# A change to a kernel

A Trainium2 kernel in raw Bass. Each change is traced through the code before it is run; then its result is given, and at the end why.

## The inputs

From the reference program:

~~~python
D_MODEL = 1024
BATCH = 1
SEQ = 256
DEPTH = 2
N_MEM = 256
ATT_GROUPS = ((128, 1), (512, 4), (2048, 16))
N_ATT_GROUPS = len(ATT_GROUPS)
ATT_HEADS = 4
ATT_HEAD_DIM = 128
ATT_WIDTH = ATT_HEADS * ATT_HEAD_DIM
Q_BLOCK = 128
HGRN_EXPAND = 128
HGRN_WIDTH = D_MODEL
HGRN_HEADS = HGRN_WIDTH // HGRN_EXPAND
HGRN_CHUNK = 64
D_FF = 2816
X_HEADS = 4
X_HEAD_DIM = D_MODEL // X_HEADS
ROPE_THETA = 10000.0
EPS = 1e-6
IN_SIZES = (N_ATT_GROUPS * ATT_WIDTH,) * 3 + (HGRN_WIDTH,) * 4 + (D_MODEL,) * 2
N_IN = sum(IN_SIZES)
HEAD_DIM = 64
D_MIX = D_MODEL
N_HEADS_A = 4
N_HEADS_B = 4
N_HEADS_C = D_MIX // HEAD_DIM - N_HEADS_A - N_HEADS_B
ROPE_DIM = HEAD_DIM // 4
ROPE_THETA_2 = 500000.0
MOBA_BLOCK = 256
MOBA_TOPK = 3
DSA_TOPK = 256
IDX_HEADS = 8
IDX_DIM = 64
N_MOD = 9
RMS_EPS = 1e-6
NEG = -1e30
D_IN = sum(SPLIT_SIZES)
_drawn_inputs = setup_inputs
def setup_inputs(seed=0):
    out = dict(first_inputs(seed))
    for name, value in second_inputs(seed + 1).items():
        if name != "x":
            out[name + "_2"] = value
    return out
def setup_inputs(seed=0):
    import zlib
    import numpy as np
    out = dict(_drawn_inputs(seed))
    spreads = {}
    factors = {'ffn1_norm': 3.086,
     'hgrn_head_norm': 4.608,
     'xattn_norm': 8.0,
     'mem_norm': 7.478,
     'ffn2_norm': 3.87,
     'qk_g_2': 8.0,
     'out_g_2': 4.01}
    for name, (base, spread) in spreads.items():
        noise = np.random.default_rng([zlib.crc32(name.encode()), seed]).standard_normal(out[name].shape)
        drawn = base * np.exp(spread * noise) if base else spread * noise
        out[name] = __import__('jax').numpy.asarray(drawn.astype(out[name].dtype))
    for name, factor in factors.items():
        out[name] = (out[name] * factor).astype(out[name].dtype)
    return out
~~~

## The kernel

This version passes the check below. Parts that the changes do not touch are left out, as marked.

~~~python
from contextlib import ExitStack
import numpy as np
import concourse.bass as bass
from concourse import mybir
F32 = mybir.dt.float32
F32R = mybir.dt.float32r
BF16 = mybir.dt.bfloat16
I32 = mybir.dt.int32
U8 = mybir.dt.uint8
ACT = mybir.ActivationFunctionType
ALU = mybir.AluOpType
AX = mybir.AxisListType
P = 128
# ... lines 14 to 17 left out
D_FF = 2816
# ... lines 19 to 29 left out
HIGHS = 3
# ... lines 31 to 47 left out
HD = 64
HA, HB, HC = 4, 4, 8
# ... lines 50 to 56 left out
FFN_C = 0
Z_QI = FFN_C + FFN_TILES
Z_KI = Z_QI + 2
Z_B = Z_KI + 1
Z_A = Z_B + 2
Z_V = Z_A + 2
Z_C = Z_V + 4
Z_O = Z_C + 4
FFN_D = Z_O + 4
# ... lines 66 to 68 left out
    at = l * TILES_1
    return [at + t for t in (FFN_A, MIX, M_F, M_Q, M_I, M_QK, M_OG, M_YB, M_YA, M_KV0, M_OUT, M_KV1, X_Q, X_V, X_O,
                             FFN_B)]
def tiles_2(l):
    at = DEPTH * TILES_1 + l * TILES_2
    return [at + t for t in (FFN_C, Z_QI, Z_V, Z_O, FFN_D)]
ONE_TOTAL = dict(
    pool_chain=12, merged_hi=2, mem_hi_ready=1, att_hi_ready=8, silu_done=24, hidden_step=44, prod_done=24,
    x_ready=16, sq_ready=16, ss_ready=4, rstd_ready=4, h_ready=16, evac_done=54, forget_ready=1, log_ready=1,
    cumsum_ready=1, decay_arg=8, decay_exp=8, e_ready=8, level_done=18, level_used=18, a_zeroed=1, rot_done=12,
    rot_scaled=12, rope_done=12, o_done=2, o_copied=2, o_ss=1, o_var=1, o_rstd=1, o_ready=1, scores_done=8,
    scores_read=12, max_ready=8, exp_ready=8, probs_ready=8, pt_done=8, pt_ready=8, pv_done=8, att_ready=8,
# ... lines 81 to 86 left out
TWO_TOTAL = dict(
    pool_chain=7, silu_done=24, hidden_step=44, prod_done=24, x_ready=12, sq_ready=12, ss_ready=3, rstd_ready=3,
    h_ready=12, evac_done=15, rot_done=7, rot_scaled=7, rope_done=7, o_done=8, o_sq=4, o_ss=4, o_var=4, o_rstd=4,
    o_ready=4, scores_done=8, scores_read=8, max_ready=8, exp_ready=8, probs_ready=8, pt_done=8, pt_ready=8,
# ... lines 91 to 124 left out
def program(nc, x_t, mem_t, pos, stream, ada, vec, con, lmask, out):
    with ExitStack() as ctx:
# ... lines 127 to 140 left out
        hq_at = (nc.sbuf_base + 31) // 32 * 32
# ... lines 142 to 144 left out
        hb = sb("hb", [P, KD, T])
# ... lines 146 to 152 left out
        def at(name, shape, offset, dt=F32):
            return nc.alloc_sbuf_tensor_at(name, shape, dt, offset=offset)
# ... lines 155 to 159 left out
        mem_hi = at("mem_hi", [P, KD, T], qk_at + KD * T * 4, F32R)
        mem_lo = at("mem_lo", [P, KD, T], qk_at + 2 * KD * T * 4, F32R)
        o_hi = at("o_hi", [P, KD, T], hq_at, F32R)
        o_lo = at("o_lo", [P, KD, T], hi_at, F32R)
# ... lines 164 to 170 stand in the diff
        con_sb = sb("con_sb", [P, C_W])
        vec_sb = sb("vec_sb", [P, VEC_W])
        lm = sb("lm", [P, LEVELS, P], U8)
        cos1 = sb("cos1", [P, T])
# ... lines 175 to 190 left out
        ps = ctx.enter_context(nc.psum_tensor("ps", [P, 8, 512], F32))
# ... lines 192 to 194 left out
        ident, ones = C(C_ID, P), C(C_ONE, P)
# ... lines 196 to 199 left out
        for name in (
            "dve_chain", "act_chain", "pool_chain", "w_hi_ready", "w_lo_ready", "merged_hi", "mem_hi_ready", "att_hi_ready", "silu_done", "hidden_step", "prod_done", "x_ready", "sq_ready",
            "ss_ready", "rstd_ready", "h_ready", "evac_done", "forget_ready", "log_ready",
            "cumsum_ready", "decay_arg", "decay_exp", "e_ready", "level_done", "level_used", "a_zeroed", "rot_done",
            "rot_scaled", "rope_done", "o_done", "o_sq", "o_copied", "o_ss", "o_var", "o_rstd", "o_ready", "scores_done",
            "scores_read", "max_ready", "exp_ready", "probs_ready", "pt_done", "pt_ready", "pv_done",
# ... lines 206 to 213 left out
        S = type("S", (), s)
# ... lines 215 to 220 left out
        def nth(which, count):
            return base.get(which.num, 0) + count
# ... lines 223 to 229 left out
        def low(dve, p):
            if p >= TILES:
                return
            dve.wait_ge(S.w_hi_ready, p + 1)
            nc.vector.tensor_tensor(ring_lo[:, p % RING, :], ring[:, p % RING, :],
                                    w_hi[:, p % HIGHS, :].bitcast(F32), ALU.subtract).then_inc(S.w_lo_ready, 1)
# ... lines 236 to 244 left out
        def project(pe, p, bank, src, inputs=None, ready=S.h_ready):
            pe.wait_ge(S.w_lo_ready, p + 1)
            for n in range(2):
                for k in range(KD):
                    if inputs is not None and n == 0 and k % 2 == 0:
                        pe.wait_ge(ready, nth(ready, inputs + k // 2 + 1))
                    mm = triple(ps[:, bank, n * T:(n + 1) * T], weights(p, k * T + n * P, k * T + (n + 1) * P),
                                both(src, k), k == 0, k == KD - 1)
            mm.then_inc(S.tile_done, 1)
        def project_tok(pe, p, bank, src):
            pe.wait_ge(S.w_lo_ready, p + 1)
            for t in range(2):
                for k in range(KD):
                    mm = triple(ps[:, bank, t * T:(t + 1) * T], both(src, k, t * P, (t + 1) * P),
# ... lines 259 to 265 left out
        h2 = (h_hi, h_lo)
# ... lines 267 to 308 left out
        def norm_dve(dve, chain, n, shift=None):
            def scaled(q):
                part = e_buf[1][:, 2 * q:2 * q + 2, :]
                nc.vector.tensor_tensor(part, part, rstd[:].unsqueeze(1).broadcast_to([P, 2, T]),
# ... lines 313 to 334 left out
        def ffn_pe(pe, p0, f, n, between=None):
            def gate_up(i, t, inputs=None):
                for which, done in ((0, S.silu_done), (1, S.prod_done)):
# ... lines 338 to 341 left out
                    for a in range(2):
                        for k in range(KD):
                            if inputs is not None and which == 0 and a == 0 and k % 2 == 0:
                                pe.wait_ge(S.h_ready, nth(S.h_ready, inputs + k // 2 + 1))
                            mm = triple(ps[:, 2 * which + i % 2, a * T:(a + 1) * T],
                                        weights(p0 + t + which, k * T + a * P, k * T + (a + 1) * P),
                                        both(h2, k), k == 0, k == KD - 1)
# ... lines 349 to 364 left out
            gate_up(0, 0, inputs=4 * n)
# ... lines 366 to 450 left out
        def residual(dve, ready, bank, scale, then=None):
            for b in range(4):
                ready(b)
                if isinstance(scale, float):
                    part = x[:, 2 * b:2 * b + 2, :].rearrange("p k t -> p (k t)")
                    nc.vector.scalar_tensor_tensor(out=part, in0=ps[:, bank + b, :], scalar=scale, in1=part,
# ... lines 457 to 489 left out
        def mem_pe(pe, which):
# ... lines 491 to 494 left out
            for k in range(KD):
                mm = nc.tensor.matmul(ps[:, 1, 0:T], ones, hb[:, k, :], start=(k == 0), stop=(k == KD - 1))
            mm.then_inc(S.mem_ss, 1)
        def mem_act(act):
            act.wait_ge(S.mem_loaded, 16)
            nc.scalar.activation(hb[:], mem[:], ACT.Square).then_inc(S.mem_sq, 1)
            act.wait_ge(S.lb_arg, 1)
            nc.scalar.activation(lb[:], lb[:], ACT.Exp).then_inc(S.lb_exp, 1)
        def tables_act(act):
# ... lines 504 to 508 left out
            nc.scalar.activation(sin1[0:HD, :], sin1[0:HD, :], ACT.Sin, scale=-1.0)
            nc.scalar.activation(sin1[HD:P, :], sin1[HD:P, :], ACT.Sin)
# ... lines 511 to 556 left out
        b_flat = hb[:].rearrange("p k t -> p (k t)")
# ... lines 558 to 564 left out
        def upper(part, half):
            return part.rearrange("p (g two c) -> p g two c", two=2, c=half)[:, :, 1, :]
        def one_pe(pe, l):
# ... lines 568 to 581 left out
            project(pe, MIX, 0, h2, inputs=4)
            for n in range(1, 12):
                if n >= 3:
                    pe.wait_ge(S.evac_done, nth(S.evac_done, n - 2))
                (project_tok if n >= 8 else project)(pe, MIX + n, n % 3, h2)
            def level(i):
# ... lines 588 to 590 left out
                for g in range(2):
                    if i >= 1:
                        pe.wait_ge(S.level_used, nth(S.level_used, 2 * (i - 1) + g + 1))
                    for hd in range(4 * g, 4 * g + 4):
                        j = hd % 4
                        if i == 0:
                            mm = nc.tensor.matmul(ps[:, 4 + 2 * g, j * P:(j + 1) * P], sta[:, hd, 0:P],
                                                  mov[:, hd, P:T], start=True, stop=True)
                            continue
# ... lines 600 to 607 left out
            for i in range(LEVELS + 1):
                for n in (2 * i, 2 * i + 1):
                    pe.wait_ge(S.evac_done, nth(S.evac_done, 12 + n - 2))
                    (project if n < 12 else project_tok)(pe, M_QK + n, (12 + n) % 3, h2)
# ... lines 612 to 614 left out
            def gate_tile(n):
                pe.wait_ge(S.evac_done, nth(S.evac_done, 30 + n - 1 if n >= 2 else 30))
                project(pe, M_OG + n, n % 2, h2)
# ... lines 618 to 651 left out
            def flip(hd):
# ... lines 653 to 657 left out
                for g in range(NG):
                    for c, at in enumerate((g * P, 3 * P + g * T, 3 * P + g * T + P)):
                        mm = nc.tensor.transpose(flipped_block(3 * g + c), p[:, at:at + P], ident)
                mm.then_inc(S.pt_done, 1)
# ... lines 662 to 686 left out
            project(pe, M_YB, 4, (o_hi, o_lo))
            weigh(HEADS - 1)
            for b in (1, 2):
                project(pe, M_YB + b, 4 + b, (o_hi, o_lo))
            pe.wait_ge(S.att_ready, nth(S.att_ready, HEADS))
            project(pe, M_YB + 3, 7, (o_hi, o_lo))
            pe.wait_ge(S.evac_done, nth(S.evac_done, 42))
# ... lines 694 to 703 left out
            for n in range(2):
                pe.wait_ge(S.yb_used, nth(S.yb_used, n + 1))
                project(pe, M_KV0 + n, 4 + n, (mem_hi, mem_lo))
            pe.wait_ge(S.merged, nth(S.merged, 2))
            for b in range(4):
                project(pe, M_OUT + b, b, h2)
            pe.wait_ge(S.yb_used, nth(S.yb_used, 3))
            project(pe, M_KV1, 6, (mem_hi, mem_lo))
            norm_pe(pe, 2, e_buf[0])
            pe.wait_ge(S.yb_used, nth(S.yb_used, 4))
            project(pe, M_KV1 + 1, 7, (mem_hi, mem_lo))
            def x_scores(hd):
                pe.wait_ge(S.evac_done, nth(S.evac_done, 46 + hd + 1))
# ... lines 717 to 724 left out
            def x_flip(hd):
# ... lines 726 to 728 left out
                for kt in range(2):
                    for t in range(2):
                        mm = nc.tensor.transpose(ps[:, 6 + hd % 2, kt * T + t * P:kt * T + (t + 1) * P],
                                                 prob[hd % 2][:, t * T + kt * P:t * T + (kt + 1) * P], ident)
                mm.then_inc(S.pt_done, 1)
            def x_value(hd):
                pe.wait_ge(S.evac_done, nth(S.evac_done, 46 + hd + 1))
                project_tok(pe, X_V + hd, hd, (mem_hi, mem_lo))
            def x_weigh(hd):
                pe.wait_ge(S.evac_done, nth(S.evac_done, 50 + hd + 1))
# ... lines 739 to 747 left out
            project(pe, X_Q, 0, h2, inputs=8)
            project(pe, X_Q + 1, 1, h2)
            x_scores(0)
            project(pe, X_Q + 2, 2, h2)
            x_scores(1)
            x_flip(0)
            project(pe, X_Q + 3, 3, h2)
# ... lines 755 to 767 left out
            project(pe, X_O, 4, h2, inputs=HEADS, ready=S.att_ready)
            for b in range(1, 4):
                project(pe, X_O + b, 4 + b, h2)
            norm_pe(pe, 3, e_buf[0])
            ffn_pe(pe, FFN_B, 1, 3)
        def one_act(act, l, chain):
# ... lines 774 to 798 left out
            def evac(p, out, bank, func=ACT.Copy, scale=1.0):
                act.wait_ge(S.tile_done, p + 1)
                src = ps[:, bank, :]
                if len(out.shape) == 3:
                    src = src.rearrange("p (a t) -> p a t", a=2)
                nc.scalar.activation(out, src, func, scale=scale).then_inc(S.evac_done, 1)
                high(act, p + HIGHS)
            for n in range(4):
                evac(M_F + n, hk[:, 2 * n:2 * n + 2, :], n % 3, ACT.Exp, -1.0)
            for n in range(4):
                evac(M_Q + n, hq[:, 2 * n:2 * n + 2, :], (4 + n) % 3, ACT.Copy, P ** -0.5)
            evac(M_I, hi[:, :, 0:T], 8 % 3)
            nc.scalar.preload_act_table_set("natural_log_exp_and_others")
            act.wait_ge(S.forget_ready, nth(S.forget_ready, 1))
            nc.scalar.activation(hb[:], hb[:], ACT.Ln).then_inc(S.log_ready, 1)
            for n in range(1, 4):
                evac(M_I + n, hi[:, :, n * T:(n + 1) * T], (8 + n) % 3)
            def turn(n):
# ... lines 817 to 819 left out
                for a, b in ((0, HD), (HD, 0)):
                    ins = nc.scalar.activation(turned[n % 2][a:a + HD, :, :],
                                               ps[b:b + HD, (12 + n) % 3, :].rearrange("p (a t) -> p a t", a=2),
# ... lines 823 to 827 left out
            for i in range(LEVELS + 1):
                if i < LEVELS:
                    decay(i)
                for n in (2 * i, 2 * i + 1):
# ... lines 832 to 834 left out
                    evac(M_QK + n, dst, (12 + n) % 3)
            def gate(n):
                if n < 4:
                    if n == 0:
                        act.wait_ge(S.e_ready, nth(S.e_ready, LEVELS))
                    evac(M_OG + n, hb[:, 2 * n:2 * n + 2, :], n % 2, ACT.Silu)
                else:
# ... lines 842 to 844 left out
                    evac(M_OG + n, buf[:, 2 * (n % 4):2 * (n % 4) + 2, :], n % 2, ACT.Tanh, 0.5)
            gate(0)
            gate(1)
            for g in range(2):
                act.wait_ge(S.o_done, nth(S.o_done, g + 1))
                act.wait_ge(S.level_done, nth(S.level_done, 2 * LEVELS + 2))
                part = ps[:, 4 + 2 * g:6 + 2 * g, :].rearrange("p b (a t) -> p (b a) t", a=2)
                nc.scalar.activation(hk[:, 4 * g:4 * g + 4, :], part, ACT.Copy)
                nc.scalar.activation(hq[:, 4 * g:4 * g + 4, :], part, ACT.Square).then_inc(S.o_copied, 1)
# ... lines 854 to 860 left out
            def exps(hd):
                act.wait_ge(S.max_ready, nth(S.max_ready, hd + 1))
                p = prob[hd % 2]
                nc.scalar.activation(p[:, 0:3 * P], p[:, 0:3 * P], ACT.Exp, bias=small[:, 0:1],
                                     accum_out=small[:, 2:3])
                nc.scalar.activation(p[:, 3 * P:], p[:, 3 * P:], ACT.Exp, bias=small[:, 1:2],
                                     accum_out=small[:, 3:4]).then_inc(S.exp_ready, 1)
            def flipped(hd):
                act.wait_ge(S.pt_done, nth(S.pt_done, hd + 1))
                if hd >= 1:
                    act.wait_ge(S.pv_done, nth(S.pv_done, hd))
                pt = prob_t[:].rearrange("p a b -> p (a b)")
                nc.scalar.activation(pt[:, 0:8 * P], ps[:, 2:4, :].rearrange("p b t -> p (b t)"), ACT.Copy)
                nc.scalar.activation(pt[:, 8 * P:], flipped_block(8), ACT.Copy).then_inc(S.pt_ready, 1)
# ... lines 875 to 878 left out
            for hd in range(HEADS):
                exps(hd)
# ... lines 881 to 887 left out
                flipped(hd)
# ... lines 889 to 903 left out
            def kv_evac(n):
                evac(M_KV0 + n if n < 2 else M_KV1 + n - 2, qk[:, 2 * n:2 * n + 2, :], 4 + n)
            def q_evac(n):
                evac(X_Q + n, hk[:, 2 * n:2 * n + 2, :], n)
            def v_evac(n):
                evac(X_V + n, val[:, :, n * T:(n + 1) * T], n)
# ... lines 910 to 928 left out
            def x_flipped(hd):
                act.wait_ge(S.pt_done, nth(S.pt_done, HEADS + hd + 1))
# ... lines 931 to 971 left out
        def one_dve(dve, l, chain):
# ... lines 973 to 1006 left out
            dve.wait_ge(S.evac_done, nth(S.evac_done, 4))
# ... lines 1008 to 1020 left out
            nc.vector.tensor_scalar(hb[:], hk[:], 2.0 ** -64, None, ALU.max).then_inc(S.forget_ready, 1)
# ... lines 1022 to 1030 left out
            def args(i):
# ... lines 1032 to 1037 left out
                b_lo, b_hi = halves(hb, half)
                if half == 2 * RUN:
                    e = e_buf[i % 2][:].rearrange("p k (c n) -> p k c n", n=RUN)
                    b = hb[:].rearrange("p k (c n) -> p k c n", n=RUN)
# ... lines 1042 to 1054 left out
            def factors(i):
                if i == 0:
                    dve.wait_ge(S.evac_done, nth(S.evac_done, 8))
# ... lines 1058 to 1062 left out
            def gather(i):
                if i == 0:
                    dve.wait_ge(S.a_zeroed, nth(S.a_zeroed, 1))
                for g in range(2):
# ... lines 1067 to 1070 left out
                    else:
                        src = ps[:, 4 + 2 * g:6 + 2 * g, :].rearrange("p b (a two t) -> p (b a) two t", a=2, two=2)
                        for t in range(2):
                            dst, mask, part = a_hg[:, 4 * g:4 * g + 4, 2 * t, :], lm[:, i - 1, :], src[:, :, t, :]
                            if i == LEVELS:
                                ins = nc.vector.copy_predicated(dst, mask.unsqueeze(1).broadcast_to([P, 4, P]), part)
                                continue
                            c = levels[i]
                            shape = [P, 4, P // (2 * c), c]
                            ins = nc.vector.copy_predicated(
                                dst.rearrange("p a (g two c) -> p a g two c", two=2, c=c)[:, :, :, 1, :],
                                upper(mask, c).unsqueeze(1).broadcast_to(shape),
                                part[:, :, 0:P // 2].rearrange("p a (g c) -> p a g c", c=c))
# ... lines 1084 to 1112 left out
            def o_gated():
                dve.wait_ge(S.evac_done, nth(S.evac_done, 34))
                for hd in range(HG):
                    ins = nc.vector.scalar_tensor_tensor(out=hk[:, hd, :], in0=hk[:, hd, :],
                                                         scalar=v_now[:, V1_HEAD + hd:V1_HEAD + hd + 1],
                                                         in1=hb[:, hd, :], op0=ALU.mult, op1=ALU.mult)
# ... lines 1119 to 1130 left out
            def soften(hd, parts, count, mask, scale, at):
                p = prob[hd % 2]
                dve.wait_ge(S.scores_done, nth(S.scores_done, count + 1))
                for src, lo, hi_ in parts:
                    if mask is None:
                        ins = nc.vector.tensor_scalar(p[:, lo:hi_], src, scale, None, ALU.mult)
                    else:
                        ins = nc.vector.scalar_tensor_tensor(out=p[:, lo:hi_], in0=src, scalar=scale,
# ... lines 1139 to 1160 left out
            for hd in range(HEADS):
                parts = ((ps[:, 4, 0:3 * P], 0, 3 * P),
                         (ps[:, 5:7, :].rearrange("p b t -> p (b t)")[:, 0:6 * P], 3 * P, 9 * P))
                if hd >= 2:
                    dve.wait_ge(S.pt_done, nth(S.pt_done, hd - 1))
# ... lines 1166 to 1181 left out
            dve.wait_ge(S.evac_done, nth(S.evac_done, 42))
            for b in range(4):
                dve.wait_ge(S.tile_done, M_YB + b + 1)
                part = e_buf[0][:, 2 * b:2 * b + 2, :].rearrange("p k t -> p (k t)")
                nc.vector.scalar_tensor_tensor(out=part, in0=part, scalar=1.0, in1=ps[:, 4 + b, :],
# ... lines 1187 to 1189 left out
            for j in range(2):
                dve.wait_ge(S.tile_done, M_YA + j + 1)
                part = e_buf[1][:, 4 * j:4 * j + 4, :].rearrange("p k t -> p (k t)")
                nc.vector.scalar_tensor_tensor(out=part, in0=part, scalar=1.0,
# ... lines 1194 to 1196 left out
                nc.vector.tensor_tensor(part, part, e_buf[0][:, 4 * j:4 * j + 4, :].rearrange("p k t -> p (k t)"),
# ... lines 1198 to 1212 left out
            def x_soften(hd):
                if hd >= 2:
                    dve.wait_ge(S.pt_done, nth(S.pt_done, HEADS + hd - 1))
# ... lines 1216 to 1251 left out
        def one_pool(pool, l):
# ... lines 1253 to 1259 left out
            for n in range(12):
                part = qk[:, 2 * n:2 * n + 2, :]
                pool.wait_ge(S.evac_done, nth(S.evac_done, 12 + n + 1))
                if n >= 1:
                    pool.wait_ge(S.rope_done, nth(S.rope_done, n))
                nc.gpsimd.tensor_tensor(rope_a[:], part, cos1[:].unsqueeze(1).broadcast_to([P, 2, T]),
# ... lines 1266 to 1268 left out
                nc.gpsimd.tensor_tensor(part, rope_a[:], turned[n % 2][:], ALU.add).then_inc(S.rope_done, 1)
# ... lines 1270 to 1288 left out
        NORMED = 3
        w_idx = small2
        score = hb[:].rearrange("p k t -> p (k t)")[:, 0:3 * P]
        dsa_mask = hb[:].rearrange("p k t -> p (k t)")[:, 3 * P:6 * P]
# ... lines 1293 to 1298 stand in the diff
        HEADS_2 = HA + HB
        def unit_cols(qt, i):
            n = P * (qt + 1)
            return slice(i * n, (i + 1) * n)
        def two_pe(pe, l):
            FFN_C, Z_QI, Z_V, Z_O, FFN_D = tiles_2(l)
# ... lines 1305 to 1307 left out
            ffn_pe(pe, FFN_C, 0, 0)
            norm_pe(pe, 1, e_buf[0])
            pe.wait_ge(S.ada_done, nth(S.ada_done, PER_FFN))
            ada_pe(pe)
# ... lines 1312 to 1318 stand in the diff
                    pe.wait_ge(S.w_lo_ready, p + 1)
                    for k in range(KD):
                        mm = triple(ps[:, 2, 0:T], weights(p, k * T, k * T + P), both(h2, k), k == 0, k == KD - 1)
                    mm.then_inc(S.tile_done, 1)
# ... lines 1323 to 1329 stand in the diff
                    pe.wait_ge(S.head_var, nth(S.head_var, j - NORMED))
                else:
                    pe.wait_ge(S.mod_ready, nth(S.mod_ready, 2))
                nc.tensor.matmul(ps[:, 3, :], C(C_BD, P),
                                 e_buf[1][:, 2 * (j - NORMED):2 * (j - NORMED) + 2, :].rearrange("p k t -> p (k t)"),
                                 start=True, stop=True).then_inc(S.head_ss, 1)
            def rotate(j):
# ... lines 1337 to 1339 left out
                else:
                    pe.wait_ge(S.evac_done, nth(S.evac_done, j + 1))
                if j >= 1:
                    pe.wait_ge(S.rot_scaled, nth(S.rot_scaled, j))
                r = HD if n == 1 else P
# ... lines 1345 to 1353 left out
            pe.wait_ge(S.evac_done, nth(S.evac_done, 3))
            for t in range(2):
                mm = nc.tensor.transpose(ps[:, 2, T + t * P:T + (t + 1) * P], fq[:, 4, t * P:(t + 1) * P], ident)
# ... lines 1357 to 1367 left out
            for u, (qt, heads) in enumerate(units):
                pe.wait_ge(S.ki_ready, nth(S.ki_ready, 1))
                if u >= 4:
                    pe.wait_ge(S.relu_ready, nth(S.relu_ready, u - 3))
                for i, j in enumerate(heads):
                    r = slice(HD * (j % 2), HD * (j % 2 + 1))
# ... lines 1374 to 1380 stand in the diff
                    pe.wait_ge(S.relu_ready, nth(S.relu_ready, len(units)))
                    pe.wait_ge(S.rope_done, nth(S.rope_done, N_ROPE))
                else:
                    pe.wait_ge(S.scores_read, nth(S.scores_read, n - 1))
                q, k = (9, 11) if n < HA else (5, 7)
                r, i = slice(HD * (n % 2), HD * (n % 2 + 1)), (n % HA) // 2
                nc.tensor.matmul(ps[:, 4 + n % 2, 0:P], fq[r, q + i, 0:P], fq[r, k + i, 0:P], start=True, stop=True)
# ... lines 1388 to 1394 stand in the diff
                q, k = fq[r, 13 + c // 2, :], fq[r, 17 + c // 2, :]
                nc.tensor.matmul(ps[:, c % 2, 0:T], k[:, 0:P], q, start=True, stop=True)
                nc.tensor.matmul(ps[:, c % 2, T:3 * P], k[:, P:T], q[:, P:T], start=True,
                                 stop=True).then_inc(S.z_done, 1)
            def flip(n):
                pe.wait_ge(S.probs_ready, nth(S.probs_ready, n + 1))
# ... lines 1401 to 1407 stand in the diff
                if c >= 1:
                    pe.wait_ge(S.arg_ready, nth(S.arg_ready, c))
                ll = st[:, 4 + c % 2, :]
                nc.tensor.matmul(ps[:, 2, 0:T], C(C_TRI, P), ll[:, 0:T], start=True, stop=False,
# ... lines 1412 to 1416 left out
            def weigh(n, w, v, at, ready, done):
# ... lines 1418 to 1420 left out
                r = slice(HD * (n % 2), HD * (n % 2 + 1))
                nc.tensor.matmul(ps[r, 7, at:at + T], val[:, 0, v:v + HD], w[:, 0:T], start=True, stop=False,
                                 skip_group_check=True)
                nc.tensor.matmul(ps[r, 7, at + P:at + T], val[:, 1, v:v + HD], w[:, T:3 * P], start=False, stop=True,
# ... lines 1425 to 1431 left out
                                 start=True, stop=True).then_inc(S.o_ss, 1)
            scores(0)
            sticks(0)
            for i in range(HEADS_2 + 3):
# ... lines 1436 to 1441 stand in the diff
                if i >= 4 and i % 2 == 0:
                    pair_sums((i - 4) // 2)
                n = i - 2
                if 0 <= n < HEADS_2:
                    weigh(n, pt2[:, n % 2, :], n * HD, 0, S.pt_ready, S.pv_done)
                    weigh(n, st[:, 6 + n % 2, :], (HEADS_2 + n) * HD, T, S.a_ready, S.o_done)
            pe.wait_ge(S.arg_ready, nth(S.arg_ready, HEADS_2))
            pe.wait_ge(S.scores_read, nth(S.scores_read, HEADS_2))
            def out_part(b, n, j):
                for k in (j, 4 + j):
                    mm = triple(ps[:, b, n * T:(n + 1) * T], weights(Z_O + b, k * T + n * P, k * T + (n + 1) * P),
                                both(h2, k), False, True, True)
# ... lines 1454 to 1466 left out
            for b in range(2, 4):
                project(pe, Z_O + b, b, h2)
            norm_pe(pe, 2, e_buf[0])
            ffn_pe(pe, FFN_D, 1, 2)
        def two_act(act, l, chain):
            FFN_C, Z_QI, Z_V, Z_O, FFN_D = tiles_2(l)
# ... lines 1473 to 1482 left out
                square(act, 4, b)
            rstd_act(act, 1)
            split_act(act, 1, mod[:, 3 * KD:4 * KD])
            high(act, Z_QI - 1 + HIGHS)
# ... lines 1487 to 1493 stand in the diff
                    nc.scalar.activation(fq[:, 2 * n:2 * n + 2, :], src, ACT.Copy).then_inc(S.evac_done, 1)
                elif n < 7:
                    at = 5 + 2 * (n - 3)
                    if n == 3:
                        act.wait_ge(S.h_ready, nth(S.h_ready, 8))
                    nc.scalar.activation(e_buf[1][:, 2 * (n - 3):2 * (n - 3) + 2, :], src,
                                         ACT.Square).then_inc(S.head_sq, 1)
                    nc.scalar.activation(fq[:, at:at + 2, :], src, ACT.Copy).then_inc(S.evac_done, 1)
# ... lines 1502 to 1508 stand in the diff
                i = j - NORMED
                act.wait_ge(S.head_var, nth(S.head_var, i + 1))
                part = e_buf[1][:, 2 * i:2 * i + 2, :]
                chain(nc.scalar.activation(part, e_buf[0][:, 2 * i:2 * i + 2, :], ACT.Ln))
                nc.scalar.activation(part, part, ACT.Exp, scale=-0.5).then_inc(S.head_rs, 1)
            nc.scalar.preload_act_table_set("natural_log_exp_and_others")
            for n in range(4):
                evac(n)
            act.wait_ge(S.wi_ready, nth(S.wi_ready, 1))
            nc.scalar.activation(w_idx[:].rearrange("p (t n) -> p t n", t=2),
                                 ps[:, 2, T:2 * T].rearrange("p (t n) -> p t n", t=2)[:, :, HD:HD + IDX],
                                 ACT.Copy).then_inc(S.wi_ready, 1)
            evac(4)
            head_rstd(3)
            evac(5)
            act.wait_ge(S.rope_done, nth(S.rope_done, 3))
            nc.scalar.activation(fq[HD:P, 4, :], fq[0:HD, 4, :], ACT.Copy).then_inc(S.ki_ready, 1)
            head_rstd(4)
            evac(6)
            head_rstd(5)
            evac(7)
            head_rstd(6)
            evac(8)
            act.wait_ge(S.head_ready, nth(S.head_ready, N_ROPE - NORMED))
            for u in range(len(units)):
                act.wait_ge(S.logit_done, nth(S.logit_done, u + 1))
# ... lines 1535 to 1545 stand in the diff
                                     accum_out=small[:, at + 3:at + 4]).then_inc(S.exp_ready, 1)
            def softplus(c):
# ... lines 1548 to 1554 stand in the diff
            def flipped(n):
                act.wait_ge(S.pt_done, nth(S.pt_done, n + 1))
# ... lines 1557 to 1562 stand in the diff
                act.wait_ge(S.pv_done, nth(S.pv_done, 2 * j + 2))
                act.wait_ge(S.o_done, nth(S.o_done, 2 * j + 2))
                src = ps[:, 7, :].rearrange("p (a t) -> p a t", a=2)
                nc.scalar.activation(hk_pairs[:, j, :, :], src, ACT.Copy)
                nc.scalar.activation(e_buf[0][:, 2 * j:2 * j + 2, :], src, ACT.Square).then_inc(S.o_sq, 1)
            def pair_rstd(j):
                act.wait_ge(S.o_var, nth(S.o_var, j + 1))
                r = e_buf[0][:, 2 * j:2 * j + 2, :]
                chain(nc.scalar.activation(r, e_buf[1][:, 2 * j:2 * j + 2, :], ACT.Ln))
# ... lines 1572 to 1586 stand in the diff
                    high(act, Z_O + b + HIGHS)
                square(act, 8, b)
            rstd_act(act, 2)
            split_act(act, 2, mod[:, 6 * KD:7 * KD])
# ... lines 1591 to 1607 left out
        def two_dve(dve, l, chain):
            FFN_C, Z_QI, Z_V, Z_O, FFN_D = tiles_2(l)
# ... lines 1610 to 1631 left out
            def head_var(j):
# ... lines 1633 to 1635 left out
                nc.vector.tensor_scalar(vv, ps[:, 3, :], 1.0 / HD, EPS, ALU.mult, ALU.add).then_inc(S.head_var, 1)
            def head_norm(j):
# ... lines 1638 to 1641 left out
                dve.wait_ge(S.evac_done, nth(S.evac_done, j + 1))
                part = fq[:, at:at + 2, :].rearrange("p k t -> p (k t)")
                g = V2_QK + (2, 3, 0, 1)[i]
                nc.vector.scalar_tensor_tensor(out=part, in0=part, scalar=v_now[:, g:g + 1], in1=rr,
                                               op0=ALU.mult, op1=ALU.mult).then_inc(S.head_ready, 1)
            def turn(j):
                at, n = ropes[j]
                r = HD if n == 1 else P
# ... lines 1650 to 1673 left out
            for u, (qt, heads) in enumerate(units):
                dve.wait_ge(S.relu_ready, nth(S.relu_ready, u + 1))
                part = score[:, 0:P] if qt == 0 else score[:, P:3 * P]
                for i, j in enumerate(heads):
                    w = w_idx[:, qt * IDX + j:qt * IDX + j + 1]
                    src = relu[:, u % 4, unit_cols(qt, i)]
                    if j == 0:
                        ins = nc.vector.tensor_scalar(part, src, w, None, ALU.mult)
                    else:
                        ins = nc.vector.scalar_tensor_tensor(out=part, in0=src, scalar=w, in1=part,
# ... lines 1684 to 1689 left out
            for r in range(TOPK // 8):
# ... lines 1691 to 1698 left out
                    ins.then_inc(S.dve_chain, 1)
                    chain.n += 1
                if r % 3 == 2:
                    low(dve, Z_V + 2 + r // 3 + HIGHS)
# ... lines 1703 to 1716 stand in the diff
                nc.vector.tensor_reduce(small[:, at:at + 1], p[:, 0:P], AX.X, ALU.max, negate=True)
# ... lines 1718 to 1724 stand in the diff
                nc.vector.tensor_scalar(p[:, P:3 * P], p[:, P:3 * P], small[:, at + 3:at + 4], None,
# ... lines 1726 to 1746 stand in the diff
                nc.vector.tensor_scalar(e_buf[1][:, 2 * j:2 * j + 2, :].rearrange("p k t -> p (k t)"), ps[:, 3, :],
                                        1.0 / HD, EPS, ALU.mult, ALU.add).then_inc(S.o_var, 1)
            def pair_scaled(j):
                dve.wait_ge(S.o_rstd, nth(S.o_rstd, j + 1))
                vv, rr = (e[:, 2 * j:2 * j + 2, :] for e in (e_buf[1], e_buf[0]))
                refine(chain, rr, vv)
                for b in range(2):
                    k = 4 * b + j
                    ins = nc.vector.scalar_tensor_tensor(out=hk[:, k, :], in0=hk[:, k, :],
                                                         scalar=v_now[:, V2_OUT + k:V2_OUT + k + 1],
                                                         in1=rr[:, b, :], op0=ALU.mult, op1=ALU.mult)
                chain(ins)
# ... lines 1759 to 1777 stand in the diff
                    low(dve, Z_O + b + HIGHS)
            residual(dve, one_by_one(dve, Z_O), 0, parts[5], z_last)
            norm_dve(dve, chain, 2, parts[6])
            low(dve, FFN_D - 1 + HIGHS)
# ... lines 1782 to 1789 left out
        def two_pool(pool, l):
# ... lines 1791 to 1797 left out
            for j, (at, n) in enumerate(ropes):
                r = HD if n == 1 else P
                part = fq[0:r, at:at + n, :]
                if j >= NORMED:
                    pool.wait_ge(S.head_ready, nth(S.head_ready, j - NORMED + 1))
                else:
                    pool.wait_ge(S.evac_done, nth(S.evac_done, j + 1))
                if j >= 1:
                    pool.wait_ge(S.rope_done, nth(S.rope_done, j))
                nc.gpsimd.tensor_tensor(rope_a[0:r, 0:n, :], part,
# ... lines 1808 to 1811 left out
                nc.gpsimd.tensor_tensor(part, rope_a[0:r, 0:n, :], rope_b[0:r, 0:n, :],
# ... lines 1813 to 1871 left out
def constants():
# ... lines 1873 to 1876 left out
    c[:, C_BD:C_BD + P] = (i[:, None] // HD == i[None, :] // HD)
# ... lines 1878 to 1881 left out
    for base in (0, HD):
# ... lines 1883 to 1903 left out
    for base in (0, r, HD, HD + r):
# ... lines 1905 to 1916 left out
def by_columns(w):
    n = w.shape[1] // T
    return w.reshape(KD, P, n, T).transpose(2, 1, 0, 3).reshape(n, P, TILE)
def by_ffn(gate, up, down):
    g, u = by_columns(gate), by_columns(up)
    d = down.reshape(CHUNKS, 2, P, D).transpose(0, 2, 1, 3).reshape(CHUNKS, P, TILE)
    tiles = [g[0], u[0]]
    for i in range(1, CHUNKS):
        tiles += [g[i], u[i], d[i - 1]]
    return tiles + [d[CHUNKS - 1]]
def layer_one(a, l):
# ... lines 1928 to 1932 left out
    tiles = by_ffn(gu[:, :D_FF], gu[:, D_FF:], a["ffn1_w_down"][l])
    for part in (fb, qb, ib, q, k, v, og, ga, gb, a["w_hgrn_branch"][l]):
        tiles += list(by_columns(part))
    tiles += list(a["w_att_branch"][l].reshape(HEADS, P, 2, 512).transpose(2, 1, 0, 3).reshape(2, P, TILE))
    kv = list(by_columns(a["xattn_wkv"][l]))
    tiles += kv[:2] + list(by_columns(a["w_mix_out"][l])) + kv[2:4]
    tiles += list(by_columns(a["xattn_wq"][l])) + kv[4:] + list(by_columns(a["xattn_wo"][l]))
    gu = a["ffn2_w_gu"][l]
    tiles += by_ffn(gu[:, :D_FF], gu[:, D_FF:], a["ffn2_w_down"][l])
    assert len(tiles) == TILES_1
    return tiles
def layer_two(a, l):
    w = a["w_in_2"][l]
    names = ("qa", "ka", "va", "qb", "kb", "vb", "qi", "ki", "wi", "qc", "kc", "vc")
    sizes = (HA * HD,) * 3 + (HB * HD,) * 3 + (IDX * HD, HD, IDX) + (HC * HD,) * 3
    part, at = {}, 0
    for name, size in zip(names, sizes):
        part[name] = w[:, at:at + size]
        at += size
    ki = np.zeros((D, T), w.dtype)
# ... lines 1953 to 1960 stand in the diff
    return tiles
def vectors(a):
    cols = []
    for l in range(DEPTH):
# ... lines 1965 to 1977 left out
def kernel(**inputs):
    import concourse.bacc as bacc
    from concourse.bass_utils import run_bass_kernel_spmd as run
    a = {k: np.asarray(v) for k, v in inputs.items()}
    tiles = []
    for l in range(DEPTH):
        tiles += layer_one(a, l)
    for l in range(DEPTH):
        tiles += layer_two(a, l)
    con, lm = constants()
    mods = np.zeros((ADA_SLOTS, P, TILE), np.float32)
    for l in range(DEPTH):
        mods[l * ADA_TILES:(l + 1) * ADA_TILES] = by_columns(a["w_ada_2"][l])
    arrays = {
        "x_t": np.ascontiguousarray(a["x"][0].T), "mem_t": np.ascontiguousarray(a["mem"][0].T),
        "pos": np.ascontiguousarray(a["positions"]), "stream": np.stack(tiles), "ada": mods, "vec": vectors(a),
# ... lines 1994 to 2002 left out
~~~

## The check

Each version is built for the chip and then run in the instruction-level simulator with its race detector on. The run must end, and the outputs must be finite and agree with the reference within bounds. A version can fail by a data race, a semaphore race, a deadlock, NaN or inf, wrong values, a read of memory that it has not written, or a refusal by the build. The simulator fills memory that was never written with NaN and refuses most reads of bytes that still belong to an earlier tile.

## Change 1, to the kernel above

~~~diff
--- before.py
+++ after.py
@@ -164,7 +164,7 @@
         att_hi = at("att_hi", [P, HEADS, T], hb_at, F32R)
         att_lo = at("att_lo", [P, HEADS, T], hb_at + HEADS * T * 4, F32R)
         prob = [at("prob0", [P, 9 * P], a_hg_at), at("prob1", [P, 9 * P], a_hg_at + 9 * P * 4)]
-        prob_2 = [at("prob_20", [P, 3 * P], hq_at), at("prob_21", [P, 3 * P], hq_at + 3 * P * 4)]
+        prob_2 = [at(f"prob_2{j}", [P, 3 * P], hq_at + j * 3 * P * 4) for j in range(3)]
         rope_a = at("rope_a", [P, 2, T], prob_t_at)
         rope_b = at("rope_b", [P, 2, T], prob_t_at + 2 * T * 4)
         turned = [rope_b, sb("turned1", [P, 2, T])]
@@ -1293,6 +1293,7 @@
         m8 = hb[:].rearrange("p k t -> p (k t)")[:, 6 * P:6 * P + 16]
         relu = e_buf[0][:].rearrange("p k t -> p (k t)").rearrange("p (u n) -> p u n", u=4)
         st = a_hg[:].rearrange("p a b c -> p (a b c)").rearrange("p (u n) -> p u n", u=8)
+        z_masked = [st[:, 0, :], st[:, 1, :], hb[:].rearrange("p k t -> p (k t)")[:, 7 * P:10 * P]]
         pt2 = prob_t
         hk_pairs, h_hi_pairs, h_lo_pairs = (b[:].rearrange("p (b j) t -> p j b t", b=2) for b in (hk, h_hi, h_lo))
         units = [(0, (0, 2, 4, 6)), (0, (1, 3, 5, 7))] + [(1, hs) for hs in ((0, 2), (1, 3), (4, 6), (5, 7))]
@@ -1312,7 +1313,7 @@
             def tile(n):
                 p = Z_QI + n
                 if n >= 3:
-                    pe.wait_ge(S.evac_done, nth(S.evac_done, n - 2))
+                    pe.wait_ge(S.evac_done, nth(S.evac_done, n if n > 13 else n - 2))
                 if n == 5:
                     pe.wait_ge(S.wi_ready, nth(S.wi_ready, 2))
                 if n == 2:
@@ -1323,7 +1324,7 @@
                 elif 7 <= n < 11:
                     project_tok(pe, p, n % 3, h2)
                 else:
-                    project(pe, p, n % 3, h2, inputs=4 if n == 0 else None)
+                    project(pe, p, n % 3 if n < 13 else 3, h2, inputs=4 if n == 0 else None)
             def head_sums(j):
                 pe.wait_ge(S.head_sq, nth(S.head_sq, j - NORMED + 1))
                 if j > NORMED:
@@ -1374,7 +1375,7 @@
                     mm = nc.tensor.matmul(ps[:, 4 + u % 4, unit_cols(qt, i)], fq[r, j // 2, qt * P:(qt + 1) * P],
                                           fq[r, 4, 0:P * (qt + 1)], start=True, stop=True)
                 mm.then_inc(S.logit_done, 1)
-            for n in range(9, 15):
+            for n in range(9, 13):
                 tile(n)
             def scores(n):
                 if n < 2:
@@ -1388,7 +1389,7 @@
                 nc.tensor.matmul(ps[:, 4 + n % 2, P:3 * P], fq[r, q + i, P:T], fq[r, k + i, :], start=True,
                                  stop=True).then_inc(S.scores_done, 1)
             def sticks(c):
-                pe.wait_ge(S.evac_done, nth(S.evac_done, 15))
+                pe.wait_ge(S.evac_done, nth(S.evac_done, 13 if c < 4 else 15))
                 if c >= 2:
                     pe.wait_ge(S.zm_ready, nth(S.zm_ready, c - 1))
                 r = slice(HD * (c % 2), HD * (c % 2 + 1))
@@ -1401,7 +1402,7 @@
                 if n >= 1:
                     pe.wait_ge(S.pt_ready, nth(S.pt_ready, n))
                 for c, at in enumerate((0, P, 2 * P)):
-                    mm = nc.tensor.transpose(ps[:, 6, c * P:(c + 1) * P], prob_2[n % 2][:, at:at + P], ident)
+                    mm = nc.tensor.transpose(ps[:, 6, c * P:(c + 1) * P], prob_2[n % 3][:, at:at + P], ident)
                 mm.then_inc(S.pt_done, 1)
             def sums(c):
                 pe.wait_ge(S.l_ready, nth(S.l_ready, c + 1))
@@ -1436,6 +1437,8 @@
                 if i + 1 < HEADS_2:
                     scores(i + 1)
                     sticks(i + 1)
+                if i in (0, 2):
+                    tile(13 + i // 2)
                 if 0 <= i - 1 < HEADS_2:
                     flip(i - 1)
                     sums(i - 1)
@@ -1487,7 +1490,7 @@
             def evac(n):
                 p = Z_QI + n
                 act.wait_ge(S.tile_done, p + 1)
-                src = ps[:, n % 3, :].rearrange("p (a t) -> p a t", a=2)
+                src = ps[:, n % 3 if n < 13 else 3, :].rearrange("p (a t) -> p a t", a=2)
                 if n == 2:
                     nc.scalar.activation(fq[:, 4, :], ps[:, 2, 0:T], ACT.Copy).then_inc(S.evac_done, 1)
                 elif n < 2:
@@ -1502,7 +1505,7 @@
                 elif n < 11:
                     nc.scalar.activation(val[:, :, (n - 7) * T:(n - 6) * T], src, ACT.Copy).then_inc(S.evac_done, 1)
                 else:
-                    at = 13 + 2 * (n - 11)
+                    at = (13, 17, 15, 19)[n - 11]
                     nc.scalar.activation(fq[:, at:at + 2, :], src, ACT.Copy).then_inc(S.evac_done, 1)
                 high(act, p + HIGHS)
             def head_rstd(j):
@@ -1535,11 +1538,11 @@
                 if u >= 4:
                     act.wait_ge(S.relu_used, nth(S.relu_used, u - 3))
                 nc.scalar.activation(relu[:, u % 4, :], ps[:, 4 + u % 4, :], ACT.Relu).then_inc(S.relu_ready, 1)
-            for n in range(9, 15):
+            for n in range(9, 13):
                 evac(n)
             def exps(n):
                 act.wait_ge(S.max_ready, nth(S.max_ready, n + 1))
-                p, at = prob_2[n % 2], 4 * (n % 2)
+                p, at = prob_2[n % 3], 4 * (n % 2)
                 nc.scalar.activation(p[:, 0:P], p[:, 0:P], ACT.Exp, bias=small[:, at:at + 1],
                                      accum_out=small[:, at + 2:at + 3])
                 nc.scalar.activation(p[:, P:3 * P], p[:, P:3 * P], ACT.Exp, bias=small[:, at + 1:at + 2],
@@ -1548,7 +1551,7 @@
                 act.wait_ge(S.zm_ready, nth(S.zm_ready, c + 1))
                 if c >= 2:
                     act.wait_ge(S.l_ready, nth(S.l_ready, c - 1))
-                zm, sp_ = st[:, c % 2, :], st[:, 2 + c % 2, :]
+                zm, sp_ = z_masked[c % 3], st[:, 2 + c % 2, :]
                 chain(nc.scalar.activation(sp_, zm, ACT.Abs))
                 chain(nc.scalar.activation(sp_, sp_, ACT.Exp, scale=-1.0))
                 nc.scalar.activation(sp_, sp_, ACT.Ln, bias=one[:]).then_inc(S.soft_ready, 1)
@@ -1557,6 +1560,7 @@
                 if n >= 2:
                     act.wait_ge(S.pv_done, nth(S.pv_done, n - 1))
                 nc.scalar.activation(pt2[:, n % 2, :], ps[:, 6, 0:3 * P], ACT.Copy).then_inc(S.pt_ready, 1)
+            def sticked(n):
                 act.wait_ge(S.arg_ready, nth(S.arg_ready, n + 1))
                 nc.scalar.activation(st[:, 6 + n % 2, :], st[:, 6 + n % 2, :], ACT.Exp).then_inc(S.a_ready, 1)
             def pair_out(j):
@@ -1572,15 +1576,27 @@
                 nc.scalar.activation(r, r, ACT.Exp, scale=-0.5).then_inc(S.o_rstd, 1)
             nc.scalar.preload_act_table_set("natural_log_exp_and_others")
             for i in range(HEADS_2 + 4):
+                if i == 3:
+                    exps(i)
+                    softplus(i)
+                    evac(14)
+                    flipped(i - 2)
+                    sticked(i - 2)
+                    continue
                 if 0 <= i - 2 < HEADS_2:
                     flipped(i - 2)
+                if i < HEADS_2:
+                    exps(i)
+                if 0 <= i - 2 < HEADS_2:
+                    sticked(i - 2)
+                if i >= 4 and i % 2 == 0:
+                    pair_out((i - 4) // 2)
+                if i < HEADS_2:
+                    softplus(i)
+                if i == 1:
+                    evac(13)
                 if i >= 5 and i % 2 == 1:
                     pair_rstd((i - 5) // 2)
-                if i < HEADS_2:
-                    exps(i)
-                    softplus(i)
-                if i >= 3 and i % 2 == 1 and i < HEADS_2 + 2:
-                    pair_out((i - 3) // 2)
             for b in range(4):
                 if b < 3:
                     act.wait_ge(S.tile_done, Z_O + b + 1)
@@ -1703,14 +1719,13 @@
                 dve.wait_ge(S.dve_chain, nth(S.dve_chain, chain.n))
             chain(nc.vector.tensor_scalar(dsa_mask, score, PICKED / 2, NEG, ALU.is_gt, ALU.mult))
             chain(nc.vector.tensor_tensor(dsa_mask, dsa_mask, C(C_M2, 3 * P), ALU.add))
-            for n in range(4, 8):
-                low(dve, Z_V + n + HIGHS)
+            low(dve, Z_V + 4 + HIGHS)
             def soften(n):
-                p, at = prob_2[n % 2], 4 * (n % 2)
+                p, at = prob_2[n % 3], 4 * (n % 2)
                 mask = C(C_M2, 3 * P) if n < HA else dsa_mask
                 dve.wait_ge(S.scores_done, nth(S.scores_done, n + 1))
-                if n >= 2:
-                    dve.wait_ge(S.pt_done, nth(S.pt_done, n - 1))
+                if n >= 3:
+                    dve.wait_ge(S.pt_done, nth(S.pt_done, n - 2))
                 nc.vector.scalar_tensor_tensor(out=p[:, 0:3 * P], in0=ps[:, 4 + n % 2, 0:3 * P], scalar=HD ** -0.5,
                                                in1=mask, op0=ALU.mult, op1=ALU.add).then_inc(S.scores_read, 1)
                 dve.wait_ge(S.scores_read, nth(S.scores_read, n + 1))
@@ -1718,7 +1733,7 @@
                 nc.vector.tensor_reduce(small[:, at + 1:at + 2], p[:, P:3 * P], AX.X, ALU.max,
                                         negate=True).then_inc(S.max_ready, 1)
             def normalise(n):
-                p, at = prob_2[n % 2], 4 * (n % 2)
+                p, at = prob_2[n % 3], 4 * (n % 2)
                 dve.wait_ge(S.exp_ready, nth(S.exp_ready, n + 1))
                 chain(nc.vector.reciprocal(small[:, at + 2:at + 4], small[:, at + 2:at + 4]))
                 nc.vector.tensor_scalar(p[:, 0:P], p[:, 0:P], small[:, at + 2:at + 3], None, ALU.mult)
@@ -1726,21 +1741,21 @@
                                         ALU.mult).then_inc(S.probs_ready, 1)
             def stick(n):
                 dve.wait_ge(S.z_done, nth(S.z_done, n + 1))
-                nc.vector.scalar_tensor_tensor(out=st[:, n % 2, :], in0=ps[:, n % 2, 0:3 * P], scalar=HD ** -0.5,
+                nc.vector.scalar_tensor_tensor(out=z_masked[n % 3], in0=ps[:, n % 2, 0:3 * P], scalar=HD ** -0.5,
                                                in1=C(C_M3, 3 * P), op0=ALU.mult,
                                                op1=ALU.add).then_inc(S.zm_ready, 1)
             def stick_log(n):
                 dve.wait_ge(S.soft_ready, nth(S.soft_ready, n + 1))
                 if n >= 2:
                     dve.wait_ge(S.cum_done, nth(S.cum_done, n - 1))
-                nc.vector.scalar_tensor_tensor(out=st[:, 4 + n % 2, :], in0=st[:, n % 2, :], scalar=0.0,
+                nc.vector.scalar_tensor_tensor(out=st[:, 4 + n % 2, :], in0=z_masked[n % 3], scalar=0.0,
                                                in1=st[:, 2 + n % 2, :], op0=ALU.max,
                                                op1=ALU.add).then_inc(S.l_ready, 1)
             def stick_arg(n):
                 dve.wait_ge(S.cum_done, nth(S.cum_done, n + 1))
                 if n >= 2:
                     dve.wait_ge(S.o_done, nth(S.o_done, n - 1))
-                nc.vector.tensor_tensor(st[:, 6 + n % 2, :], st[:, n % 2, :], ps[:, 2, 0:3 * P],
+                nc.vector.tensor_tensor(st[:, 6 + n % 2, :], z_masked[n % 3], ps[:, 2, 0:3 * P],
                                         ALU.subtract).then_inc(S.arg_ready, 1)
             def pair_var(j):
                 dve.wait_ge(S.o_ss, nth(S.o_ss, j + 1))
@@ -1759,19 +1774,25 @@
                 chain(nc.vector.tensor_copy(h_hi_pairs[:, j, :, :], hk_pairs[:, j, :, :]))
                 nc.vector.tensor_tensor(h_lo_pairs[:, j, :, :], hk_pairs[:, j, :, :],
                                         h_hi_pairs[:, j, :, :].bitcast(F32), ALU.subtract).then_inc(S.o_ready, 1)
-            for i in range(HEADS_2 + 4):
-                if 0 <= i - 2 < HEADS_2:
-                    stick_arg(i - 2)
+            for i in range(HEADS_2 + 5):
                 if i < HEADS_2:
                     soften(i)
                     stick(i)
+                if i == 3:
+                    low(dve, Z_V + 6 + HIGHS)
+                if 0 <= i - 2 < HEADS_2:
+                    stick_arg(i - 2)
                 if 0 <= i - 1 < HEADS_2:
                     normalise(i - 1)
                     stick_log(i - 1)
-                if i >= 4 and i % 2 == 0 and i < HEADS_2 + 4:
-                    pair_var((i - 4) // 2)
+                if i == 1:
+                    low(dve, Z_V + 5 + HIGHS)
+                if i == 5:
+                    low(dve, Z_V + 7 + HIGHS)
                 if i >= 5 and i % 2 == 1:
-                    pair_scaled((i - 5) // 2)
+                    pair_var((i - 5) // 2)
+                if i >= 6 and i % 2 == 0:
+                    pair_scaled((i - 6) // 2)
             def z_last(b):
                 gains(dve, 8, parts[7], b)
                 if b < 3:
@@ -1953,8 +1974,10 @@
     ki[:, :HD], ki[:, HD:HD + IDX] = part["ki"], part["wi"]
     tiles = by_ffn(a["ffn_w1_2"][l, 0], a["ffn_w3_2"][l, 0], a["ffn_w2_2"][l, 0])
     for w_ in (part["qi"], ki, part["qb"], part["kb"], part["qa"], part["ka"], part["va"], part["vb"],
-               part["vc"], part["qc"], part["kc"]):
+               part["vc"]):
         tiles += list(by_columns(w_))
+    for q, k in zip(by_columns(part["qc"]), by_columns(part["kc"])):
+        tiles += [q, k]
     tiles += list(by_columns(a["w_out_2"][l]))
     tiles += by_ffn(a["ffn_w1_2"][l, 1], a["ffn_w3_2"][l, 1], a["ffn_w2_2"][l, 1])
     assert len(tiles) == TILES_2
~~~

### Trace

**1. The hunks, in order.**
- `prob_2` grows from two to three buffers at `hq_at + j*1536` bytes.
- New name `z_masked`: `st` slots 0 and 1, plus `hb` columns 7P:10P.
- `tile(n)`: tile 14 waits `evac_done` 14. Tiles 13 and 14 go to PSUM bank 3.
- PE emits tiles 9..12 before the head loop. 13 and 14 move into it at i=0 and i=2.
- `sticks(c)` waits `evac_done` 13 for c<4, else 15.
- `flip`, `exps`, `soften` and `normalise` index `prob_2` by n%3. `small` stays at 4*(n%2).
- `evac` reads bank 3 for n≥13, and its `fq` slots are (13,17,15,19).
- ACT: `sticked` is split from `flipped`, the loop is reordered, and evac(13) and evac(14) move inside.
- DVE: `low` calls are spread out, `soften` waits on an older flip, `stick_arg` moves after `stick`, and the pair work comes one trip later.
- The host interleaves the column tiles of qc and kc.

**2. Do host order, `fq` slots and `sticks` agree?** Z_V = Z_QI+7, Z_C = Z_QI+11, Z_O = Z_QI+15. The host now lists q0,k0,q1,k1 as tiles 11..14. These land at `fq` 13, 17, 15, 19. `sticks(c)` reads `fq[r, 13 + c // 2]` and `fq[r, 17 + c // 2]`: c=0..3 needs 13,14 and 17,18, written by evac(11) and evac(12), hence the count 13. c=4..7 needs 15,16 and 19,20, hence 15. Consistent; the tile total is unchanged.

**3. Bank 3 for tiles 13 and 14.** The nearest earlier users are `head_sums` (PE) and `head_var` (DVE read of `ps[:, 3, :]`). Tile 13's own wait is only `evac_done` 11, but `sticks(0)` already made PE wait for 13. On ACT, evac(9..12) stand behind `act.wait_ge(S.head_ready, ... N_ROPE - NORMED)`, and `head_ready` comes from `head_norm`, which uses `head_var`'s result. So the old reads are done. Tile 14 overwrites bank 3 after `evac_done` 14, that is, after evac(13) read it. The next user is `pair_sums(0)` at PE i=4, but `sticks(4)` at i=3 has waited for 15, so evac(14) has finished. No two engines meet in bank 3 there.

**4. Banks 0, 1, 2 after the shortening.** Tiles 10, 11, 12 sit in banks 1, 2, 0. `sticks(0)` writes bank 0 and `sticks(1)` bank 1 after evac 13; `sums` writes bank 2 later still. All evacuated.

**5. Are weights ready, in order, without a cycle?** `high` in evac(n) makes tile n+3: evac(11)→14, 12→15, 13→16, 14→17. `low` order on DVE: `Z_V + 4 + HIGHS` = tile 14 before the loop (HIGHS=3), 15 at i=1, 16 at i=3, 17 at i=5. Then `Z_O + b + HIGHS` starts at 18. Ascending, none skipped. Tile 13's `low` belongs to the pick loop, whose round count is left out; the next `low` was tile 14 before the change too. Tile 14 needs `low` 14, before the loop. `low` 16 needs evac(13), ACT i=1; `low` 17 needs evac(14), ACT i=3. The ring's size and load waits are left out.

**6. Deadlock: first trips.**
- DVE i=0,1: soften and stick 0 and 1, normalise(0), stick_log(0), `low` 15. PE gives scores and sticks 0 and 1 without a zm wait, then tile 13.
- ACT i=0,1: exps and softplus 0 and 1, evac(13).
- PE i=1: scores(2) waits `scores_read` 1; sticks(2) `zm_ready` 1; flip(0); sums(0).
- DVE i=2: soften(2), stick(2), stick_arg(0) on `cum_done` 1, normalise(1), stick_log(1).
- ACT i=2: flipped(0), exps(2), sticked(0), softplus(2).
- PE i=2: scores(3), sticks(3), tile 14 (`evac_done` 14), flip(1) on `pt_ready` 1, sums(1), weigh(0).
- DVE i=3: soften(3) on `pt_done` 1, stick(3), `low` 16, stick_arg(1), normalise(2).
- ACT i=3: exps(3), softplus(3), evac(14), flipped(1), sticked(1). Tile 14 precedes flip(1) on PE and ACT takes them in that order.
- PE i=3: sticks(4) needs evac(14), which does not depend on it. Nothing loops back.

**7. Deadlock: middle and end.** ACT i=4: flipped(2), exps(4), sticked(2), pair_out(0). The last wants `o_done` 2 from weigh(1), PE i=3. PE i=4: pair_sums(0) after pair_out(0), then weigh(2). DVE i=5: pair_var(0) takes `o_ss` 1; ACT i=5: pair_rstd(0) takes `o_var` 1; DVE i=6: pair_scaled(0) takes `o_rstd` 1. At the end: PE i=10 pair_sums(3), ACT i=10 pair_out(3) and i=11 pair_rstd(3), DVE i=11 pair_var(3) and i=12 pair_scaled(3). The ranges 11, 12 and 13 cover these. Every pair runs exactly once.

**8. `prob_2` with three slots but `small` with two.** soften(3) rewrites slot 0 after `pt_done` 1 = flip(0); soften(n) generally waits for flip(n-3). Closed by `dve.wait_ge(S.pt_done, nth(S.pt_done, n - 2))`. Could soften(2) overwrite `small[:, 0:2]` while exps(0) reads it as bias? normalise(0) at DVE i=1 waited `exp_ready` 1, so exps(0) is complete. Could exps(2) overwrite `small[:, 2:4]` while normalise(0) reads them? exps(2) waits `max_ready` 3, signalled by a reduce behind normalise(0) on DVE; the Trainium skill says the VectorE queue is strict FIFO, and a held instruction waits for all earlier ones. Completion order across two DVE operations is not spelled out there, but exps also relies on the second reduce's increment covering the first reduce, which carries none. Further, stick_log, a chained reciprocal and other operations lie between.

**9. `z_masked` reuse.** stick(3) overwrites slot 0 at DVE i=3. Readers: softplus(0), closed by stick_log(0)'s `soft_ready` 1; stick_log(0) and stick_arg(0), on DVE at i=1 and i=2, before stick(3), closed by soften(3)'s wait for its own `scores_read` 4 ahead of stick(3). For PE, stick_arg(0)'s subtraction goes to `st` 6, not to this slot. stick_arg now follows stick(i), but three slots separate i from i-2. Slot i%3 was last read for i-3, in trip i-1.

**10. The new bytes.** `hb` has 8*256 = 2048 columns; score 0:384, mask 384:768, m8 768:784, new slot 896:1280: disjoint and in bounds. stick(2) writes it before softplus(2) reads. `prob_2[2]` ends at hq_at+4608 bytes, inside the 8192 that `o_hi` also spans. Whether something else in the second program lives in that upper part is in left-out lines; printed code shows `hq` used only by the first program. Operands are SBUF fp32 with one PSUM input: legal.

**11. Other guards.** softplus writes `st` 2+c%2 after `l_ready` c-1; `sticked` follows `arg_ready`; `pt2` keeps its `pv_done` wait. weigh(2) reuses bank 7 after pair_sums(0), whose input pair_out(0) wrote after its Copy of bank 7; the wait lines themselves are left out. pair_var moved a trip later: pair_sums(1) at PE i=6 stands behind flip(5), needing normalise(5) at DVE i=6, behind pair_var(0).

**12. Weighing.** No fault emerges from the printed lines. The riskiest new access is tile 14 in bank 3, closed by `evac_done` 14 before it and `sticks(4)`'s wait for 15 after it. Next is the shared `small` under three `prob_2` slots, closed by normalise(n-2)'s `exp_ready` wait. The remaining doubt is what else occupies the new `hb` and `hq` bytes. A pass is expected.

Verdict before the run: it passes the check (chance of passing: 84 in 100).

### Result

The version passed the check. It also gave the right result on a Trainium2 chip.

## Why change 1 passed

A near version failed with a data race:

~~~text
RaceCondition: Single-core race (core 0)
READ(prob_21_63) without proper synchronization with prior op WRITE(prob_21_63) which is Activation instruction #835, but this READ is only synchronized with Activation instructions through #834.
Prior Instruction I-26637 : ACT Activation wait:S[max_ready]>=21 out=[dt.float32@prob_21_63_set:[[384, 128], [1, 128]], dt.float32@small_set+2:[[16, 128], [1, 1]]] in=[dt.float32@prob_21_63_set:[[384, 128], [1, 128]], dt.float32@small_set:[[16, 128], [1, 1]], 1, 0] func=ActivationFunctionType.Exp 
[cut]
~~~

From that version to this one:

~~~diff
--- before.py
+++ after.py
@@ -1403,5 +1403,5 @@
                     pe.wait_ge(S.pt_ready, nth(S.pt_ready, n))
                 for c, at in enumerate((0, P, 2 * P)):
-                    mm = nc.tensor.transpose(ps[:, 6, c * P:(c + 1) * P], prob_2[n % 2][:, at:at + P], ident)
+                    mm = nc.tensor.transpose(ps[:, 6, c * P:(c + 1) * P], prob_2[n % 3][:, at:at + P], ident)
                 mm.then_inc(S.pt_done, 1)
             def sums(c):
~~~

The tightest place is the third `prob_2` buffer. Every user of a head must pick the same slot. `soften`, `exps`, `normalise` and `flip` all use `prob_2[n % 3]`, and `soften(n)` reuses a slot only after `dve.wait_ge(S.pt_done, nth(S.pt_done, n - 2))`, which covers flip(n-3).

The near version differs in one line: `flip` reads `prob_2[n % 2]`. The message's writer waits for `max_ready` 21. The two first-program layers contribute 16, so this is the fifth head, and the write is the first activation of exps(4) into slot 1. The message does not name the reader. It is likely flip(3), whose 3 % 2 is 1.

flip(3) waits for `pt_ready` 3, signalled by flipped(2). On ACT, exps(4) follows directly after flipped(2), which fits "only synchronized with Activation instructions through #834" when #835 is needed. With `n % 3`, flip(3) reads slot 0, where head 3 was written, and `probs_ready` 4 orders it after normalise(3).

flip(2) would also have taken head 3's slot, but `pt_ready` 2 comes from flipped(1), which follows exps(3) on ACT, so it is ordered and merely wrong data. The deciding rule, that a read must be ordered after the write of the same bytes, comes from the message; the slot indices come from the code.

The trace in hindsight. Step 8 carried the verdict on `prob_2`. It closed reuse by `soften`, but never tested that `flip` uses the same index; step 1 only lists that line.

Step 8 is false where it says "stick_log, a chained reciprocal and other operations lie between". normalise(0)'s reciprocal comes before its reads of `small`, and normalise(1) follows soften(2), so no reciprocal lies between. For exps(2) a firmer order exists: flipped(0) precedes it on ACT and waits for flip(0), which waits for `probs_ready` 1.

Steps 5, 10 and 11 leaned on left-out lines: ring loads, other tenants of the upper `hq` bytes, and the waits before `weigh`. The pass settles these for the checker, and the correct chip run showed no harm.

To carry over. When a change adds a buffer to a rotation, check that every producer and consumer of an item uses the new modulus. Then check that the reuse wait counts back by the new number of buffers.
